# A change to a kernel

A Trainium2 kernel in raw Bass. Each change is traced through the code before it is run; then its result is given, and at the end why.

## The inputs

From the reference program:

~~~python
D_MODEL = 2048
BATCH = 1
SEQ = 512
DEPTH = 1
DEC_BATCH = 8
DEC_SEQ = 4
PAST_LEN = 2048
PAGE_SIZE = 128
D_MIX = D_MODEL
N_GROUPS = 4
D_GROUP = D_MIX // N_GROUPS
HEAD_DIM = 64
N_HEADS_FOX = D_GROUP // HEAD_DIM
N_HEADS_SB = D_GROUP // HEAD_DIM
POOL_WINDOWS = (2, 4, 8, 16)
POOL_MAX = max(POOL_WINDOWS)
POOL_CH = D_GROUP // len(POOL_WINDOWS)
CONV_W = 4
LRU_BLOCKS = 8
LRU_BLOCK_DIM = D_GROUP // LRU_BLOCKS
LRU_C = 8.0
D_FF = 4 * D_MODEL
D_IN = 9 * D_GROUP + N_HEADS_FOX
QBLOCK = 128
FORGET_BIAS = 2.0
EPS = 1e-6
kernel_name = 'hybrid_pool_rglru_fox_stickbreak_step'
~~~

The reference program's inputs, by name, type and shape:

~~~text
x_prompt: float32 [1, 512, 2048]
x_sample: float32 [8, 4, 2048]
cache_fox_kv: float32 [1, 160, 128, 2, 8, 64]
cache_fox_logf: float32 [1, 160, 128, 8]
cache_sb_kv: float32 [1, 160, 128, 2, 8, 64]
state_pool: float32 [1, 8, 15, 512]
state_conv: float32 [1, 8, 3, 512]
state_lru: float32 [1, 8, 512]
page_table: int32 [8, 16]
norm1_g: float32 [1, 2048]
w_in: float32 [1, 2048, 4616]
pool_w: float32 [1, 4, 128, 128]
pool_scale: float32 [1, 512]
conv_w: float32 [1, 4, 512]
conv_b: float32 [1, 512]
lru_wa: float32 [1, 8, 64, 64]
lru_ba: float32 [1, 512]
lru_wx: float32 [1, 8, 64, 64]
lru_bx: float32 [1, 512]
lru_lambda: float32 [1, 512]
fox_bf: float32 [1, 8]
fox_q_g: float32 [1, 64]
fox_k_g: float32 [1, 64]
out_g: float32 [1, 2048]
w_out: float32 [1, 2048, 2048]
norm2_g: float32 [1, 2048]
w_up: float32 [1, 2048, 8192]
w_down: float32 [1, 8192, 2048]
~~~

## The kernel

This version passes the check below. Parts that the changes do not touch are left out, as marked.

~~~python
from contextlib import ExitStack
import numpy as np
import concourse.bass as bass
from concourse import mybir
F32 = mybir.dt.float32
F32R = mybir.dt.float32r
I32 = mybir.dt.int32
ALU = mybir.AluOpType
ACT = mybir.ActivationFunctionType
AX_X = mybir.AxisListType.X
P = 128
D_MODEL, D_GROUP, D_FF = 2048, 512, 8192
SEQ, DEC_BATCH, DEC_SEQ = 512, 8, 4
NEW = DEC_BATCH * DEC_SEQ
TOK = SEQ + NEW
HALF = TOK // 2
EXTRA = 92
THIRD = HALF - EXTRA
SPAN = HALF + EXTRA
PAGE, PAST = 128, 2048
PAGES = PAST // PAGE
POOL_PAGES = 160
HEADS, HEAD_DIM = 8, 64
PAIRS = HEADS // 2
KEYS = PAST + NEW
KT = D_MODEL // P
GT = D_GROUP // P
ROWS = 32
POOL_MAX, CONV_W = 16, 4
LRU_C = 8.0
EPS = 1e-6
MASKED = -1.0e30
CHUNK = 2048
IN_GROUPS, OUT_GROUPS, FF_CHUNKS = 9, 4, 16
C_IN = 1
C_OUT = C_IN + 4 * IN_GROUPS
# ... lines 37 to 44 stand in the diff
for _name, _n in _W:
    PARAM[_name] = _at
    _at += _n
N_PARAM = _at
_K = [("ident", P), ("ones", P), ("same_head", P), ("fox_mask", P), ("sb_mask", P),
      ("pool_rec", GT * POOL_MAX), ("minus_one", 1)]
CONST, _at = {}, 0
for _name, _n in _K:
    CONST[_name] = _at
    _at += _n
N_CONST = _at
_D = [("fox_new", DEC_BATCH * NEW), ("sb_new", DEC_BATCH * NEW), ("own_head", D_GROUP), ("spread", P),
      ("before", P), ("after", P), ("same_row", P), ("query", DEC_SEQ)]
DCONST, _at = {}, 0
for _name, _n in _D:
    DCONST[_name] = _at
    _at += _n
N_DCONST = _at
def build_step(nc, xT, weights, w_early, params, consts, dconsts, pool_w, lru_w, state_pool,
               state_conv, state_lru, fox_k, fox_v, sb_k, sb_v, logf_cache, page_rows, page_ids,
               y_out, kv_out, logf_out, pool_p, conv_p, lru_p, pool_s, conv_s, lru_s, part):
    ctx = ExitStack()
    BASE = 16512
    A_CONST = BASE
    A_RAW = A_CONST + 8192 + 4096 + 2176
    A_PROJ = A_RAW + 6 * CHUNK * 4
    SLOT = GT * TOK * 4
    A_ACT = A_PROJ + IN_GROUPS * SLOT
    A_END = 229344
    def at(name, shape, dt, offset):
        return nc.alloc_sbuf_tensor_at(name, shape, dt, offset=offset)
    class Region:
        def __init__(self, start, end):
            self.next, self.end = start, end
        def take(self, name, shape, dt=F32):
            size = int(np.prod(shape[1:])) * 4
            t = at(name, shape, dt, self.next)
            self.next += (size + 31) // 32 * 32
            assert self.next <= self.end, (name, self.next, self.end)
            return t
    r = Region(A_CONST, A_CONST + 8192)
    const = r.take("const", [P, N_CONST])
    par = r.take("par", [P, N_PARAM])
    logit = r.take("logit", [HEADS, TOK])
    derived = r.take("derived", [P, 24])
    idx = r.take("idx", [P, 8], I32)
    ids = r.take("ids", [1, DEC_BATCH * PAGES], I32)
    stat = r.take("stat", [P, 2, 4])
    dstat = r.take("dstat", [P, 24])
    top = r.take("top", [1, P])
    r.end += 4096
    xh = [r.take(f"xh{i}", [P, HALF]) for i in range(X_SLOTS - 1)]
    r = Region(A_RAW, A_PROJ)
    w_raw = [r.take(f"w_raw{i}", [P, CHUNK]) for i in range(2)]
    w_hi = [r.take(f"w_hi{i}", [P, CHUNK], F32R) for i in range(2)]
    w_lo = [r.take(f"w_lo{i}", [P, CHUNK], F32R) for i in range(2)]
    proj = at("proj", [P, IN_GROUPS, GT, TOK], F32, A_PROJ)
    x_act = at("x_act", [P, KT, 2 * TOK], F32R, A_ACT)
    x_in = at("x_in", [P, KT, TOK], F32, A_PROJ + 5 * SLOT)
    r = Region(A_PROJ, A_PROJ + SLOT)
    n1_tmp = [r.take(f"n1_tmp{i}", [P, TOK]) for i in range(4)]
    r = Region(A_PROJ + FV * SLOT, A_PROJ + (FV + 1) * SLOT)
    psum_a = r.take("psum_a", [P, POOL_MAX + SEQ])
    psum_b = r.take("psum_b", [P, POOL_MAX + SEQ])
    pseq_a = r.take("pseq_a", [P, DEC_BATCH, POOL_MAX - 1 + DEC_SEQ])
    pseq_b = r.take("pseq_b", [P, DEC_BATCH, POOL_MAX - 1 + DEC_SEQ])
    pool_w_sb = r.take("pool_w_sb", [P, GT, P])
    r = Region(A_PROJ + SQ * SLOT, A_PROJ + (SQ + 1) * SLOT)
    ext_pool = r.take("ext_pool", [P, GT, DEC_BATCH, POOL_MAX - 1 + DEC_SEQ])
    pool_d = [r.take(f"pool_d{i}", [P, TOK]) for i in range(2)]
    ext_conv = r.take("ext_conv", [P, GT, DEC_BATCH, CONV_W - 1 + DEC_SEQ])
    r = Region(A_PROJ + SK * SLOT, A_PROJ + (SK + 1) * SLOT)
    lx = r.take("lx", [P, TOK])
    lr = r.take("lr", [P, TOK])
    li = r.take("li", [P, TOK])
    la = r.take("la", [P, TOK])
    r = Region(A_PROJ + SV * SLOT, A_PROJ + (SV + 1) * SLOT)
    lm = r.take("lm", [P, TOK])
    lru_w_sb = r.take("lru_w_sb", [P, 2, GT, P])
    seq_a = r.take("seq_a", [P, DEC_BATCH, DEC_SEQ + 1])
    seq_u = r.take("seq_u", [P, DEC_BATCH, DEC_SEQ + 1])
    seq_h = r.take("seq_h", [P, DEC_BATCH, DEC_SEQ + 1])
    h0 = r.take("h0", [P, GT, DEC_BATCH])
    last_h = r.take("last_h", [P, GT])
    seq_last = r.take("seq_last", [P, GT, DEC_BATCH])
    r = Region(A_PROJ + G_LRU * SLOT, A_PROJ + (G_LRU + 1) * SLOT)
    sq_tmp = r.take("sq_tmp", [P, TOK])
    rs_tmp = r.take("rs_tmp", [P, TOK])
    y_sum = r.take("y_sum", [P, TOK])
    y_rs = r.take("y_rs", [P, TOK])
    r = Region(A_RAW, A_PROJ)
    k_ring = r.take("k_ring", [P, 4, 4, PAIRS, PAGE])
    decay = r.take("decay", [P, 2, PAGE * 4 + NEW])
    dconst = r.take("dconst", [P, N_DCONST])
    pc = r.take("pc", [P, SEQ])
    c_prompt = r.take("c_prompt", [HEADS, SEQ])
# ... lines 141 to 153 stand in the diff
    pts = r.take("pts", [P, SEQ])
    pt_new = r.take("pt_new", [NEW, P])
    r = Region(A_PROJ + SV * SLOT, A_PROJ + (SV + 1) * SLOT)
    d_p = r.take("d_p", [P, PAGE * 4 + NEW])
    d_l = r.take("d_l", [P, PAGE * 4 + NEW])
    pt_t = r.take("pt_t", [P, 4, P])
    o_own = r.take("o_own", [P, D_GROUP])
    d_r = at("d_r", [P, PAGE * 4 + NEW], F32, A_CONST + 8192 + 4096)
    hid = at("hid", [P, 2, GT, 2 * TOK], F32R, A_PROJ)
    x_res = at("x_res", [P, KT, TOK], F32, A_PROJ + 4 * SLOT)
    r = Region(A_PROJ + 8 * SLOT, A_ACT)
    n2_tmp = [r.take(f"n2_tmp{i}", [P, TOK]) for i in range(4)]
    r = Region(A_CONST + 8192, A_RAW)
    sum_tmp = [r.take(f"sum_tmp{i}", [P, TOK]) for i in range(2)]
    bank = ctx.enter_context(nc.psum_tensor("bank", [P, 8, 512], F32))
    spare = bank[:, 6:8, 0:HALF]
    def halves(x):
        return x.rearrange("p (h t) -> p h t", h=2)
    def high_of(row):
        return halves(row[:, 0:2 * SPAN])[:, :, 0:HALF]
    def low_a(row):
        return halves(row[:, 0:2 * SPAN])[:, :, HALF:SPAN]
    def low_b(row):
        return halves(row[:, 2 * SPAN:])
    def tile_of(n):
        return 3 * (n % 2)
    def cc(name, a=0, n=1):
        return const[:, CONST[name] + a:CONST[name] + a + n]
    ident, ones, same_head = cc("ident", 0, P), cc("ones", 0, P), cc("same_head", 0, P)
    def dc(name, a=0, n=1):
        return dconst[:, DCONST[name] + a:DCONST[name] + a + n]
    def pcol(name, k=0):
        return par[:, PARAM[name] + k:PARAM[name] + k + 1]
    minus_one = const[0:1, N_CONST - 1:N_CONST]
    def sem(name):
        return ctx.enter_context(nc.semaphore(name))
    consts_in = sem("consts_in")
    x_loaded = [sem(f"x_loaded{i}") for i in range(4)]
    w_loaded = [sem(f"w_loaded{i}") for i in range(2)]
    w_high = sem("w_high")
    w_low = sem("w_low")
    strips = sem("strips")
    evac = sem("evac")
    extra = sem("extra")
    added = sem("added")
    squares = sem("squares")
    summed = sem("summed")
    sums_out = sem("sums_out")
    rstd = sem("rstd")
    normed = sem("normed")
    a_high = sem("a_high")
    a_low = sem("a_low")
# ... lines 206 to 268 left out
    xh_loaded = [sem(f"xh_loaded{i}") for i in range(X_SLOTS)]
    xh_summed = sem("xh_summed")
    xh_stored = [sem(f"xh_stored{i}") for i in range(X_SLOTS)]
# ... lines 272 to 280 left out
    d_shift = sem("d_shift")
    d_weight = sem("d_weight")
    d_part = sem("d_part")
    d_total = sem("d_total")
    d_scale = sem("d_scale")
    d_pt = sem("d_pt")
    d_ptsb = sem("d_ptsb")
# ... lines 288 to 291 left out
    xr_in = sem("xr_in")
# ... lines 293 to 299 left out
        def then(self, ins):
            ins.then_inc(self.s, 1)
            self.n += 1
            return self.n
        def wait(self, n=None):
# ... lines 305 to 309 left out
    def load_chunk(sp, c0, i=0, step=0):
# ... lines 311 to 338 left out
    def multiply_tile(pe, c0, n, per=0, i=0, step=0, split=None, between=None):
# ... lines 340 to 343 left out
        for k in range(KT):
            if split is not None:
                pe.wait_ge(a_low, split + k + 1)
# ... lines 347 to 351 left out
    def multiply_pair(pe, c0, n, split=None):
# ... lines 353 to 355 left out
        for m in range(2):
            pe.wait_ge(evac, n + m + 1)
            for k in range(2 * GT):
                if split is not None and m == 0:
                    pe.wait_ge(a_low, split + k + 1)
# ... lines 361 to 386 left out
    def square_tiles(act, src, t0, tiles, tmp, k0, ready):
        for t in tiles:
# ... lines 389 to 392 left out
            elif t0 > 0:
                act.wait_ge(a_low, k - 1)
            nc.scalar.activation(tmp[t % 2][:], src(t), ACT.Square).then_inc(squares, 1)
    def norm_act(act, own, src, jobs, tmp, k0, j0, ready, between=None, squared=False):
        for j, (t0, n) in enumerate(jobs):
# ... lines 398 to 405 left out
            nc.scalar.activation(rs, spare, ACT.Ln, scale=1.0 / (n * P), bias=EPS
# ... lines 407 to 409 left out
            nc.scalar.activation(rs, rs, ACT.Exp, scale=-0.5).then_inc(rstd, 1)
# ... lines 411 to 421 left out
    def norm_dve(dve, src, gain, jobs, tmp, k0, j0, between=None, summed_up=False):
        for j, (t0, n) in enumerate(jobs):
# ... lines 424 to 431 left out
            def low(t):
                dve.wait_ge(a_high, k0 + t + 1)
                low_parts(x_act[:, t], tmp[t % 2][:], a_low)
            for t in range(t0, t0 + n):
                if t >= t0 + 2:
                    dve.wait_ge(a_low, k0 + t - 1)
# ... lines 438 to 442 left out
            dve.wait_ge(a_low, k0 + t0 + n)
# ... lines 444 to 455 left out
    y_slot = [Y_FOX, Y_SB]
    K_Y, K_2, J_Y, J_2 = KT, KT + 2 * GT, 1, 3
    EARLY = [Y_POOL, Y_LRU]
# ... lines 459 to 478 left out
    def _(sp):
# ... lines 480 to 485 left out
        for c in range(2, C_OUT):
            load_chunk(sp, c)
            if c == 4:
                sp.wait_ge(a_low, KT)
# ... lines 490 to 495 left out
            if c == 12:
                sp.wait_ge(evac, 2 + 9)
                sp.dma_start(pool_p, proj[:, U_POOL, :, SEQ - POOL_MAX + 1:SEQ]).then_inc(src_out, 16)
                sp.dma_start(conv_p, proj[:, X_LRU, :, SEQ - CONV_W + 1:SEQ]).then_inc(src_out, 16)
# ... lines 500 to 525 left out
                for c in range(4):
                    page = sp.value_load(ids[0:1, PAGES * b + 4 * j + c:PAGES * b + 4 * j + c + 1], min_val=0,
                                         max_val=POOL_PAGES - 1)
                    if u >= 1 and j == 0 and c == 0:
                        sp.wait_ge(d_score, u)
                    sp.dma_start(k_ring[:, j, c].rearrange("p h k -> p (h k)"),
                                 (fox_k, sb_k)[x][bass.ds(page, 1)].rearrange("a p n -> (a p) n")
                                 ).then_inc(k_loaded[j], 16)
        def half(t, i):
            return t[:, i // 2, HALF * (i % 2):HALF * (i % 2) + HALF]
        def load_early_weights(t):
            if t >= 2:
                sp.wait_ge(wo_done, 2 * t - 2)
            sp.dma_start(wo[t % 2][:].rearrange("p k n -> p (k n)"), w_early[t]).then_inc(wo_loaded[t % 2], 16)
        def load_residual(i):
            if i >= X_SLOTS:
                sp.wait_ge(xh_stored[i % X_SLOTS], 16 * (i // X_SLOTS))
            sp.dma_start(xh[i % X_SLOTS][:], half(xT, i)).then_inc(xh_loaded[i % X_SLOTS], 16)
        def store_part(i):
            sp.wait_ge(xh_summed, i + 1)
            sp.dma_start(half(part, i), xh[i % X_SLOTS][:]).then_inc(xh_stored[i % X_SLOTS], 16)
        load_keys(0)
        for t in range(2):
            load_early_weights(t)
        for i in range(2):
            load_residual(i)
        sp.wait_ge(lf_rows, 1)
        for b in range(DEC_BATCH):
            r0 = ROWS * (b % 4) + ROWS - HEADS
            k0 = 4 * PAGE + DEC_SEQ * b
            sp.dma_start(decay[r0:r0 + HEADS, b // 4, k0:k0 + DEC_SEQ],
                         logit[:, SEQ + DEC_SEQ * b:SEQ + DEC_SEQ * b + DEC_SEQ]).then_inc(decay_in, 16)
        for u in range(2 * DEC_BATCH):
            if u + 1 < 2 * DEC_BATCH:
                load_keys(u + 1)
            if u >= 1:
                store_part(2 * u - 2)
                store_part(2 * u - 1)
                if u + 1 < KT:
                    load_early_weights(u + 1)
            if u + 1 < KT:
                load_residual(2 * u + 2)
                load_residual(2 * u + 3)
        store_part(UNITS - 2)
        store_part(UNITS - 1)
        for s in range(X_SLOTS):
            sp.wait_ge(xh_stored[s], 16 * ((UNITS - 1 - s) // X_SLOTS + 1))
        sp.wait_ge(kv_stored, 16 * 3)
        sp.wait_ge(outs, 16 * n_outs[0])
        sp.wait_ge(early_outs, 4 * 16)
        sp.wait_ge(src_out, 2 * 16)
        end_stage(sp, 2)
        load_chunk(sp, C_OUT)
        load_chunk(sp, C_OUT + 1)
        for q in range(4):
            sp.dma_start(x_res[:, 4 * q:4 * q + 4], part[:, 4 * q:4 * q + 4]).then_inc(xr_in, 16)
        with sp.Fori(0, (CHUNKS - C_OUT - 2) // 2) as i:
            load_chunk(sp, C_OUT + 2, i, 2)
            load_chunk(sp, C_OUT + 3, i, 2)
        for q in range(4):
            sp.wait_ge(added, KT * (FF_CHUNKS + 1) - KT + 4 * (q + 1))
            sp.dma_start(y_out[:, 4 * q:4 * q + 4], x_res[:, 4 * q:4 * q + 4]).then_inc(outs, 16)
            n_outs[0] += 1
        sp.wait_ge(outs, 16 * n_outs[0])
    @block.gpsimd
    def _(pool):
        own = Own(pool, pool_own)
        pool.wait_ge(consts_in, 32)
        pool.dma_start(idx[:], page_rows).then_inc(lf_gather, 16)
        pool.wait_ge(lf_gather, 16)
        own.then(nc.gpsimd.tensor_scalar(idx[:], idx[:], float(HEADS), par[:, PARAM["head_row"]:PARAM["head_row"] + 1],
                                         ALU.mult, ALU.add))
        pool.wait_ge(a_low, KT)
        PRE = POOL_MAX - 1
        own.then(nc.gpsimd.memset(psum_a[:, 0:POOL_MAX], 0.0))
        own.then(nc.gpsimd.memset(psum_b[:, 0:POOL_MAX], 0.0))
        pool.wait_ge(small_in, 16 * 5)
        pool.wait_ge(evac, 2 + 5)
        nc.gpsimd.tensor_copy(ext_pool[:, :, :, PRE:],
                              proj[:, U_POOL, :, SEQ:].rearrange("p g (b t) -> p g b t", b=DEC_BATCH)
                              ).then_inc(ext_ready, 1)
        for g in range(GT):
            w = 2 ** (g + 1)
            u = proj[:, U_POOL, g]
            if g >= 2:
                pool.wait_ge(spare_mm, SPARE["pool", g - 2] + 1)
            d = pool_d[g % 2]
            own.wait()
            own.then(nc.gpsimd.tensor_copy(psum_a[:, POOL_MAX:], u[:, 0:SEQ]))
            own.wait()
            pool.wait_ge(ext_ready, 2)
            own.then(nc.gpsimd.tensor_copy(pseq_a[:], ext_pool[:, g]))
            a, b, sa, sb_ = psum_a, psum_b, pseq_a, pseq_b
            for level in range(g + 1):
                back = 2 ** level
                own.wait()
                own.then(nc.gpsimd.tensor_tensor(b[:, POOL_MAX:], a[:, POOL_MAX:],
                                                 a[:, POOL_MAX - back:POOL_MAX + SEQ - back], ALU.add))
                lo = 2 * back - 1
                own.then(nc.gpsimd.tensor_tensor(sb_[:, :, lo:], sa[:, :, lo:], sa[:, :, lo - back:PRE + DEC_SEQ - back],
                                                 ALU.add))
                a, b, sa, sb_ = b, a, sb_, sa
            own.wait()
            own.then(nc.gpsimd.tensor_scalar(d[:, 0:SEQ], a[:, POOL_MAX:], 1.0 / w, None, ALU.mult))
            own.then(nc.gpsimd.tensor_scalar(d[:, SEQ:].rearrange("p (b t) -> p b t", b=DEC_BATCH), sa[:, :, PRE:],
                                             1.0 / w, None, ALU.mult))
            own.wait()
            own.then(nc.gpsimd.tensor_tensor(d[:, 0:POOL_MAX], a[:, POOL_MAX:2 * POOL_MAX],
                                             cc("pool_rec", g * POOL_MAX, POOL_MAX), ALU.mult))
# ... lines 635 to 649 left out
        def load_values(u):
            b, x = divmod(u, 2)
            for c in range(4):
                n = 4 * u + c
                for j in range(4):
                    page = pool.value_load(ids[0:1, PAGES * b + 4 * j + c:PAGES * b + 4 * j + c + 1], min_val=0,
                                           max_val=POOL_PAGES - 1)
                    if j == 0 and n >= V_SLOTS:
                        pool.wait_ge(d_av, n - V_SLOTS + 1)
                    pool.dma_start(v_ring[:, n % V_SLOTS, j],
# ... lines 660 to 666 left out
    def _(act):
        own = Own(act, act_own)
        def f(out, in_, func, **kw):
            return nc.scalar.activation(out, in_, func, **kw)
# ... lines 671 to 675 left out
        def softplus_lam():
# ... lines 677 to 679 left out
            own.then(f(e1, e1, ACT.Exp, scale=-1.0))
            own.wait()
            f(e1, e1, ACT.Ln, bias=1.0).then_inc(lam_ln, 1)
        def forget_log():
            lf_e = rs_tmp[0:HEADS]
            act.wait_ge(evac, 2 + 1)
            own.then(f(lf_e, logit[:], ACT.Abs, bias=par[0:HEADS, PARAM["fox_b"]:PARAM["fox_b"] + 1]))
            own.wait()
            own.then(f(lf_e, lf_e, ACT.Exp, scale=-1.0))
            own.wait()
            f(lf_e, lf_e, ACT.Ln, bias=1.0).then_inc(lf_ln, 1)
        def gate_exps(g):
# ... lines 692 to 695 left out
            for name, e, bias in (("a", lr, g), ("x", li, 4 + g)):
                act.wait_ge(spare_mm, SPARE[name, g] + 1)
                f(halves(e[:]), spare, ACT.Exp, scale=-1.0, bias=derived[:, bias:bias + 1]).then_inc(spare_read, 1)
        def gate_sigmoids(g):
            for n, e in enumerate((lr, li)):
# ... lines 701 to 703 left out
                f(e[:], e[:], ACT.Exp, scale=-1.0).then_inc(gates_sig, 1)
            act.wait_ge(gates_sig, 2 * g + 1)
            f(la[:], lr[:], ACT.Exp, scale=derived[:, 8 + g:9 + g]).then_inc(decay_act, 1)
            f(lm[:], lr[:], ACT.Tanh, scale=derived[:, 12 + g:13 + g]).then_inc(decay_act, 1)
        def input_scale(g):
            act.wait_ge(mult_sq, g + 1)
            f(lm[:], lm[:], ACT.Sqrt).then_inc(mult_ready, 1)
            act.wait_ge(evac, 2 + 1 + GT * G_LRU + g + 1)
            f(lr[:], proj[:, G_LRU, g], ACT.Square).then_inc(gelu_in, 1)
        def gelu_curve(g):
            act.wait_ge(gelu_arg, g + 1)
            f(lr[:], lr[:], ACT.Tanh, scale=0.7978845608028654).then_inc(gelu_tanh, 1)
        def pool_out(g):
            act.wait_ge(src_out, 32)
            act.wait_ge(spare_mm, SPARE["pool", g] + 1)
            f(halves(proj[:, Y_POOL, g]), spare, ACT.Copy, scale=pcol("pool_scale", g)).then_inc(spare_read, 1)
        def head_square(t):
# ... lines 721 to 725 left out
            f(sq_tmp[:], proj[:, (FQ, FK)[t // 4], t % 4], ACT.Square).then_inc(head_sq, 1)
        def head_root(t):
# ... lines 728 to 730 left out
            own.then(f(halves(rs_tmp[:]), spare, ACT.Ln, scale=1.0 / HEAD_DIM, bias=EPS))
            own.wait()
            f(rs_tmp[:], rs_tmp[:], ACT.Exp, scale=-0.5).then_inc(head_rs, 1)
        def early_root(p):
            act.wait_ge(y_mm, p + 1)
            f(halves(y_rs[:]), spare, ACT.Ln, scale=1.0 / D_GROUP, bias=EPS).then_inc(y_ln, 1)
            act.wait_ge(y_ln, p + 1)
            f(y_rs[:], y_rs[:], ACT.Exp, scale=-0.5).then_inc(y_root, 1)
        for c in range(C_OUT):
# ... lines 740 to 760 left out
            if c == 1 + GT * G_LRU:
                act.wait_ge(new_lf, 1)
            if c == 1 + GT * SQ:
# ... lines 764 to 786 left out
        def prompt_logs(i):
# ... lines 788 to 792 left out
            own.then(f(a, a, ACT.Exp, scale=-1.0))
            own.wait()
            f(a, a, ACT.Ln, bias=1.0).then_inc(s_ln, 1)
        def prompt_exp(i):
            n = (i % 4 + 1) * P
            act.wait_ge(f_max, i + 1)
            if i >= 2:
                act.wait_ge(f_pt, i - 1)
            f(pf[i % 2][:, 0:n], bank[:, 0, 0:n], ACT.Exp, bias=stat[:, i % 2, 0:1],
              accum_out=stat[:, i % 2, 1:2]).then_inc(f_exp, 1)
        def prompt_turned(k):
            n = (k % 4 + 1) * P
            act.wait_ge(s_pt, k + 1)
            if k >= 1:
                act.wait_ge(s_av, k)
            f(pts[:, 0:n], bank[:, 2, 0:n], ACT.Copy).then_inc(s_ptsb, 1)
        def prompt_weights(i):
            n = (i % 4 + 1) * P
            act.wait_ge(s_diff, i + 1)
            if i >= 2:
                act.wait_ge(s_pt, i - 1)
            f(ps[i % 2][:, 0:n], pa[i % 2][:, 0:n], ACT.Exp).then_inc(s_prob, 1)
        def prompt_out(k):
            h, q = divmod(k, 4)
            o = HEAD_DIM * ((h + 1) % 2)
            act.wait_ge(s_av, k + 1)
            f(proj[o:o + HEAD_DIM, Y_SB, h // 2, P * q:P * q + P], bank[o:o + HEAD_DIM, 3, P:2 * P], ACT.Copy
              ).then_inc(s_y, 1)
        def seq_exp(u):
            act.wait_ge(d_max, u // 2 + 1)
            if u >= 1:
                act.wait_ge(d_pt, u)
            own.then(f(d_p[:, 0:SEQ], bank[:, 4], ACT.Exp, bias=dstat[:, 2:3], accum_out=dstat[:, 4:5]))
            f(d_p[:, SEQ:], bank[:, 5, 0:NEW], ACT.Exp, bias=dstat[:, 2:3], accum_out=dstat[:, 5:6]
              ).then_inc(d_prob, 1)
        def seq_logs(u):
            act.wait_ge(d_score, u + 1)
            own.then(f(d_l[:, 0:SEQ], bank[:, 4], ACT.Abs))
            own.then(f(d_l[:, SEQ:], bank[:, 5, 0:NEW], ACT.Abs))
            own.wait()
            own.then(f(d_l[:], d_l[:], ACT.Exp, scale=-1.0))
            own.wait()
            f(d_l[:], d_l[:], ACT.Ln, bias=1.0).then_inc(d_ln, 1)
        def seq_weights(u):
            act.wait_ge(d_diff, u // 2 + 1)
            f(d_p[:], d_p[:], ACT.Exp).then_inc(d_prob, 1)
        def seq_turned(u):
            act.wait_ge(d_pt, u + 1)
            if u >= 1:
                act.wait_ge(d_av, 4 * u)
            own.then(f(pt_t[:], bank[:, 5].rearrange("p (j r) -> p j r", j=4), ACT.Copy))
            f(pt_new[:], bank[0:NEW, 6, 2 * P:3 * P], ACT.Copy).then_inc(d_ptsb, 1)
# ... lines 845 to 853 stand in the diff
                if not odd and u % 2 == 1:
                    seq_logs(u)
                if odd:
                    seq_turned(u)
                prompt_logs(i)
                if not odd and u % 2 == 0:
                    seq_exp(u)
                prompt_exp(i)
            if i >= 1:
                prompt_turned(i - 1)
            if i < UNITS:
                if odd:
                    seq_weight(u)
                elif u % 2 == 1:
                    seq_weights(u)
                prompt_weights(i)
            if i >= 1:
                prompt_out(i - 1)
        act.wait_ge(s_y, UNITS)
        end_stage(act, 2)
        norm_act(act, own, y_src, NORMY, n2_tmp, K_Y, J_Y, lambda e, t: None, lambda: high_part(act, C_OUT))
        for t in range(KT):
            c = C_OUT + t // 2
            if t % 2 == 0:
                high_part(act, c + 1)
            if t >= 2:
                act.wait_ge(added, t - 1)
            copy_extra(act, halves(sum_tmp[(T_OUT + t) % 2][:]), T_OUT + t, 4 * c + 2 * (t % 2) + 2)
            square_tiles(act, lambda t: x_res[:, t], 0, range(t, t + 1), n2_tmp, K_2,
                         lambda e, t: e.wait_ge(added, t + 1))
        norm_act(act, own, lambda t: x_res[:, t], NORM2, n2_tmp, K_2, J_2, None, squared=True)
        def up(c0, t0, h0_, slot, k0, i=0, step=0):
            hp = step // 2
            def high(j):
                act.wait_ge(sq_in, h0_ + j + 1 + hp * i)
                f(high_of(hid[:, slot, j]), halves(n2_tmp[2 + j % 2][:]), ACT.Copy).then_inc(hid_h, 1)
            for j in range(4):
                high_part(act, c0 + j + 1, i, step)
                if j >= 1:
                    high(j - 1)
                if j < 2:
                    act.wait_ge(added, k0 - 1 + j + 2 * step * i)
                else:
                    act.wait_ge(sq_in, h0_ + j - 1 + hp * i)
                copy_extra(act, halves(sum_tmp[(t0 + j) % 2][:]), t0 + j, 4 * (c0 + j) + 4 + 4 * step * i)
            high(3)
        def down(c0, t0, k0, i=0, step=0, last=False):
            per_k = 2 * step
            for j in range(4):
                if not (last and j == 3):
                    high_part(act, c0 + j + 1, i, step)
# ... lines 905 to 918 left out
    def _(dve):
        own = Own(dve, dve_own)
# ... lines 921 to 948 left out
        def convolve(g):
            if g == 0:
                dve.wait_ge(small_in, 16 * 5)
                dve.wait_ge(evac, 2 + 1 + GT * (X_LRU + 1))
                v.tensor_copy(ext_conv[:, :, :, PRE:], proj[:, X_LRU, :, SEQ:].rearrange("p g (b t) -> p g b t", b=DEC_BATCH)
# ... lines 954 to 958 left out
            x = proj[:, X_LRU, g]
# ... lines 960 to 1008 left out
        def gated_output(g):
            gate = proj[:, G_LRU, g]
# ... lines 1011 to 1018 left out
            v.scalar_tensor_tensor(out=proj[:, Y_LRU, g], in0=lr[:], scalar=0.5, in1=lx[:], op0=ALU.mult, op1=ALU.mult
                                   ).then_inc(lru_y, 1)
        def head_scale(t):
            x = proj[:, (FQ, FK)[t // 4], t % 4]
# ... lines 1023 to 1048 left out
        for c in range(C_OUT):
# ... lines 1050 to 1069 left out
            if c == 1 + GT * SK:
                dve.wait_ge(evac, 2 + 1 + GT * SK)
                v.tensor_scalar(proj[:, SQ], proj[:, SQ], HEAD_DIM ** -0.5, None, ALU.mult).then_inc(q_scaled, 1)
# ... lines 1073 to 1085 left out
        for x in range(2):
            for h in range(2):
                o = HEAD_DIM * h
                for a in range(PAIRS):
                    src = proj[o:o + HEAD_DIM, (FQ, SQ)[x], a, SEQ:].rearrange("p (b t) -> p b t", b=DEC_BATCH)
# ... lines 1091 to 1099 left out
        own.then(v.tensor_copy(dstat[:, 16:18], bank[:, 7, 0:2]))
        own.wait()
        for g in range(2):
            v.tensor_scalar(decay[:, g], decay[:, g], dstat[:, 16 + g:17 + g], -1.0, ALU.add, ALU.mult
# ... lines 1104 to 1115 left out
        def prompt_out(k):
# ... lines 1117 to 1119 left out
            v.tensor_copy(proj[o:o + HEAD_DIM, Y_FOX, h // 2, P * q:P * q + P], bank[o:o + HEAD_DIM, 3, 0:P]
                          ).then_inc(f_y, 1)
        def prompt_sums(i):
            n = (i % 4 + 1) * P
            a, z = pa[i % 2][:, 0:n], bank[:, 1, 0:n]
            dve.wait_ge(s_ln, i + 1)
            own.then(v.scalar_tensor_tensor(out=a, in0=z, scalar=0.0, in1=a, op0=ALU.max, op1=ALU.add))
            own.wait()
            own.then(v.tensor_tensor_scan(pc[:, 0:n][:, ::-1], ones[:, 0:1].to_broadcast([P, n]), a[:, ::-1], 0.0,
                                          ALU.mult, ALU.add))
            own.wait()
            v.tensor_tensor(a, z, pc[:, 0:n], ALU.subtract).then_inc(s_diff, 1)
        def prompt_prob(i):
            n = (i % 4 + 1) * P
            dve.wait_ge(f_exp, i + 1)
            own.then(v.reciprocal(stat[:, i % 2, 2:3], stat[:, i % 2, 1:2]))
            own.wait()
            v.tensor_scalar(pf[i % 2][:, 0:n], pf[i % 2][:, 0:n], stat[:, i % 2, 2:3], None, ALU.mult
                            ).then_inc(f_prob, 1)
        def seq_max(u):
            dve.wait_ge(d_score, u + 1)
            own.then(v.tensor_reduce(dstat[:, 0:1], bank[:, 4], AX_X, ALU.max, negate=True))
            own.then(v.tensor_reduce(dstat[:, 1:2], bank[:, 5, 0:NEW], AX_X, ALU.max, negate=True))
            own.wait()
            own.then(v.tensor_tensor(dstat[:, 2:3], dstat[:, 0:1], dstat[:, 1:2], ALU.min))
            own.wait()
            v.tensor_scalar(dstat[:, 3:4], dstat[:, 2:3], -1.0, None, ALU.mult).then_inc(d_max, 1)
        def seq_total(u):
            dve.wait_ge(d_prob, u + 1)
            own.then(v.tensor_tensor(dstat[:, 6:7], dstat[:, 4:5], dstat[:, 5:6], ALU.add))
        def seq_sums(u):
            dve.wait_ge(d_ln, u // 2 + 1)
            for t, z in ((slice(0, SEQ), bank[:, 4]), (slice(SEQ, SEQ + NEW), bank[:, 5, 0:NEW])):
                own.then(v.scalar_tensor_tensor(out=d_l[:, t], in0=z, scalar=0.0, in1=d_l[:, t], op0=ALU.max,
                                                op1=ALU.add))
            own.wait()
            own.then(v.tensor_tensor_scan(d_r[:, ::-1], ones[:, 0:1].to_broadcast([P, SEQ + NEW]), d_l[:, ::-1], 0.0,
                                          ALU.mult, ALU.add))
            own.wait()
            dve.wait_ge(d_pt, u)
            own.then(v.tensor_tensor(d_p[:, 0:SEQ], bank[:, 4], d_r[:, 0:SEQ], ALU.subtract))
            v.tensor_tensor(d_p[:, SEQ:], bank[:, 5, 0:NEW], d_r[:, SEQ:], ALU.subtract).then_inc(d_diff, 1)
        def seq_top(u):
            dve.wait_ge(d_stat, u // 2 + 1)
            own.then(v.tensor_reduce(top[:, 0:ROWS], bank[0:1, 4, 0:P].rearrange("p (j r) -> p r j", j=4), AX_X, ALU.max))
            own.wait()
            v.tensor_copy(top[:, ROWS:].rearrange("p (j r) -> p j r", j=3),
                          top[:, 0:ROWS].rearrange("p (j r) -> p j r", j=1).to_broadcast([1, 3, ROWS])).then_inc(d_top, 1)
        def seq_part(u):
            dve.wait_ge(d_weight, u + 1)
            own.wait()
            v.tensor_tensor(dstat[:, 7:8], dstat[:, 6:7], dstat[:, 8:9], ALU.mult).then_inc(d_part, 1)
# ... lines 1172 to 1178 stand in the diff
                v.tensor_scalar(dstat[:, 12:16], dc("query", 0, DEC_SEQ), dstat[:, 10:11], None, ALU.mult
                                ).then_inc(d_scale, 1)
            else:
                dve.wait_ge(d_weight, u + 1)
                v.tensor_scalar(dstat[:, 12:16], dc("query", 0, DEC_SEQ), dstat[:, 8:9], None, ALU.mult
                                ).then_inc(d_scale, 1)
        def seq_own(u):
            dve.wait_ge(d_av, 4 * u + 4)
            v.tensor_tensor(o_own[:], bank[:, 6], dc("own_head", 0, D_GROUP), ALU.mult).then_inc(d_own, 1)
        def seq_y(u):
            b, x = divmod(u, 2)
            dve.wait_ge(d_comb, u + 1)
            v.tensor_copy(proj[:, (Y_FOX, Y_SB)[x], :, SEQ + DEC_SEQ * b:SEQ + DEC_SEQ * b + DEC_SEQ],
                          bank[:, 6, 0:PAIRS * DEC_SEQ].rearrange("p (a t) -> p a t", a=PAIRS)).then_inc(d_y, 1)
        def early_sum(i):
            x = xh[i % X_SLOTS][:]
            dve.wait_ge(wo_done, i + 1)
            dve.wait_ge(xh_loaded[i % X_SLOTS], 16 * (i // X_SLOTS + 1))
            v.tensor_tensor(x, x, bank[:, 7, 0:HALF], ALU.add).then_inc(xh_summed, 1)
        for i in range(UNITS + 1):
            u, odd = divmod(i, 2)
            if i >= 1:
                early_sum(i - 1)
            if odd and u % 2 == 0:
                seq_top(u)
            if not odd and u >= 1:
                seq_own(u - 1)
            if not odd and u < 16 and u % 2 == 0:
                seq_max(u)
            if i < UNITS:
                prompt_max(i)
            if not odd and u >= 1:
                seq_y(u - 1)
            if i >= 1:
                prompt_turned(i - 1)
                prompt_out(i - 1)
            if not odd and u < 16 and u % 2 == 1:
                seq_sums(u)
            if i < UNITS:
                prompt_sums(i)
                if odd and u % 2 == 0:
                    seq_part(u)
                prompt_prob(i)
            if not odd and u < 16 and u % 2 == 0:
                seq_total(u)
            if odd:
                seq_scale(u)
        dve.wait_ge(f_y, UNITS)
        dve.wait_ge(d_y, 16)
        own.wait()
        end_stage(dve, 2)
        norm_dve(dve, y_src, lambda t: pcol("out_g", 2 * GT + t), NORMY, n2_tmp, K_Y, J_Y, lambda: low_part(dve, C_OUT))
# ... lines 1231 to 1279 left out
    def _(pe):
        mm = nc.tensor.matmul
        pe.wait_ge(consts_in, 32)
        norm_pe(pe, NORM1, n1_tmp, 0, 0)
        def small_product(use, w, x):
# ... lines 1285 to 1291 left out
            for h in range(2):
                ins = mm(spare[:, h], w, x[:, h * HALF:h * HALF + HALF], start=True, stop=True)
# ... lines 1294 to 1306 left out
        for c in range(C_OUT):
# ... lines 1308 to 1318 left out
            if c in EARLY_AT:
                pe.wait_ge(y_sq, EARLY_AT.index(c) + 1)
                pe.wait_ge(head_rs, c - HEAD_AT + 1)
                for h in range(2):
                    ins = mm(spare[:, h], ones, y_sum[:, h * HALF:h * HALF + HALF], start=True, stop=True)
# ... lines 1324 to 1340 left out
        mm(bank[:, 7, 0:2], dc("before", 0, P), decay[:, :, 4 * PAGE - 1], start=True, stop=True).then_inc(decay_carry, 1)
        pe.wait_ge(head_norm, 8)
        pe.wait_ge(q_scaled, 1)
        pe.wait_ge(c_ready, 1)
        pe.wait_ge(q_padded, 18)
        pe.wait_ge(decay_ready, 2)
        def scores(i):
            h, q = divmod(i, 4)
            n = P * (q + 1)
            o = [HEAD_DIM * (h % 2), HEAD_DIM * ((h + 1) % 2)]
            s = [bank[:, x, 0:n] for x in range(2)]
            if i >= 1:
                pe.wait_ge(f_exp, i)
            mm(s[0], ident[0:HEADS, h:h + 1].to_broadcast([HEADS, P]), c_prompt[:, 0:n], start=True, stop=False)
            if i >= 1:
                pe.wait_ge(s_diff, i)
            for x in range(2):
                rows = slice(o[x], o[x] + HEAD_DIM)
                mm(s[x], proj[rows, (FQ, SQ)[x], h // 2, P * q:P * q + P], proj[rows, (FK, SK)[x], h // 2, 0:n],
                   start=(x == 1), stop=False)
            for x in range(2):
                mm(s[x][:, P * q:n], ident, cc(("fox_mask", "sb_mask")[x], 0, P), start=False, stop=True
                   ).then_inc((f_score, s_score)[x], 1)
        def turn(k, x):
            pe.wait_ge((f_prob, s_prob)[x], k + 1)
            if x == 1:
                pe.wait_ge(f_ptsb, k + 1)
            elif k >= 1:
                pe.wait_ge(s_ptsb, k)
            src, n = (pf, ps)[x][k % 2], k % 4 + 1
            for j in range(n):
                ins = nc.tensor.transpose(bank[:, 2, P * j:P * j + P], src[:, P * j:P * j + P], ident)
            ins.then_inc((f_pt, s_pt)[x], 1)
        def weigh(k, x):
            h, q = divmod(k, 4)
            if x == 1:
                h ^= 1
            o = HEAD_DIM * (h % 2)
            if x == 0 and k >= 1:
                pe.wait_ge(f_y, k)
                pe.wait_ge(s_y, k)
            if x == 1:
                pe.wait_ge(s_ptsb, k + 1)
                pe.wait_ge(f_y, k + 1)
            for j in range(q + 1):
                ins = mm(bank[o:o + HEAD_DIM, 3, P * x:P * x + P], v_tok[x][:, j, HEAD_DIM * h:HEAD_DIM * h + HEAD_DIM],
                         (ptf, pts)[x][:, P * j:P * j + P], start=(j == 0), stop=(j == q))
            ins.then_inc((f_av, s_av)[x], 1)
        def seq_scores(u):
            b, x = divmod(u, 2)
            s, g = b % 4, b // 4
            if u >= 1:
# ... lines 1393 to 1398 stand in the diff
            if x == 0:
                rows = slice(ROWS * s, ROWS * s + ROWS)
                mm(new[3 * ROWS:], dc("spread", 3 * ROWS, ROWS)[rows], decay[rows, g, SEQ:], start=False, stop=False)
                mm(bank[:, 4], dc("spread", 0, P)[rows], decay[rows, g, 0:SEQ], start=True, stop=False)
            for a in range(PAIRS):
                mm(new[3 * ROWS:], q_pad[x][:, b, a], k_new[x][:, a], start=False, stop=(a == 3))
            for j in range(4):
                pe.wait_ge(k_loaded[j], 64 * (u + 1))
            for a in range(PAIRS):
                for j in range(4):
                    ins = mm(bank[ROWS * j:ROWS * j + ROWS, 4], q_pad[x][:, b, a], k_ring[:, j, :, a],
                             start=(x == 1 and a == 0), stop=(a == 3))
            ins.then_inc(d_score, 1)
        def seq_turn(u):
            pe.wait_ge(d_prob, u + 1)
            if u >= 1:
                pe.wait_ge(d_y, u)
            for c in range(4):
# ... lines 1417 to 1438 stand in the diff
                if c == 3:
                    mm(bank[3 * ROWS:, 6], pt_new[:, 3 * ROWS:], v_new[x][:], start=False, stop=False)
                for j in range(4):
                    ins = mm(bank[ROWS * j:ROWS * j + ROWS, 6], pt_t[:, c, ROWS * j:ROWS * j + ROWS], v_ring[:, (4 * u + c) % V_SLOTS, j],
                             start=(c == 0), stop=(c == 3))
                ins.then_inc(d_av, 1)
        def seq_combine(u):
            pe.wait_ge(d_own, u + 1)
            pe.wait_ge(d_scale, u + 1)
            for a in range(PAIRS):
                ins = mm(bank[:, 6, DEC_SEQ * a:DEC_SEQ * a + DEC_SEQ], o_own[:, P * a:P * a + P], dstat[:, 12:16],
                         start=True, stop=True)
            ins.then_inc(d_comb, 1)
        def early_product(i, part_):
            t, h = divmod(i, 2)
            if part_ == 0:
                pe.wait_ge(wo_loaded[t % 2], 16 * (t // 2 + 1))
                if i >= 1:
                    pe.wait_ge(xh_summed, i)
            for k in (2 * part_, 2 * part_ + 1):
                y = proj[:, EARLY[k // GT], k % GT, HALF * h:HALF * h + HALF]
                ins = mm(bank[:, 7, 0:HALF], wo[t % 2][:, k], y, start=(k == 0), stop=(k == 2 * GT - 1))
            if part_ == 3:
                ins.then_inc(wo_done, 1)
        pe.wait_ge(y_normed, 2 * GT)
        for i in range(UNITS + 1):
            u, odd = divmod(i, 2)
            if not odd and u < 16:
                seq_scores(u)
            if not odd and u >= 1:
                seq_combine(u - 1)
            if odd:
                seq_turn(u)
                if u % 2 == 0:
                    seq_stat(u)
            if i < UNITS:
                early_product(i, 0)
                scores(i)
            if i >= 1:
                turn(i - 1, 0)
            if i < UNITS:
                early_product(i, 1)
            if i >= 1:
                turn(i - 1, 1)
            if odd:
                seq_shift(u)
            if i < UNITS:
                early_product(i, 2)
            if i >= 1:
                weigh(i - 1, 0)
# ... lines 1489 to 1498 left out
        norm_pe(pe, NORMY, n2_tmp, K_Y, J_Y)
        for j in range(KT // 2):
            multiply_pair(pe, C_OUT + j, T_OUT + 2 * j, split=K_Y if j == 0 else None)
# ... lines 1502 to 1519 left out
def constants():
# ... lines 1521 to 1531 left out
    put("minus_one", np.full((P, 1), -1, np.float32))
# ... lines 1533 to 1546 left out
    put_d("after", ((i % ROWS == j % ROWS) & (i // ROWS > j // ROWS)).astype(np.float32))
    put_d("same_row", (i % ROWS == j % ROWS).astype(np.float32))
# ... lines 1549 to 1640 left out
~~~

## The check

Each version is built for the chip and then run in the instruction-level simulator with its race detector on. The run must end, and the outputs must be finite and agree with the reference within bounds. A version can fail by a data race, a semaphore race, a deadlock, NaN or inf, wrong values, a read of memory that it has not written, or a refusal by the build. The simulator fills memory that was never written with NaN and refuses most reads of bytes that still belong to an earlier tile.

## Change 1, to the kernel above

~~~diff
--- before.py
+++ after.py
@@ -37,8 +37,8 @@
 C_MLP = C_OUT + 2 * OUT_GROUPS
 CHUNKS = C_MLP + 8 * FF_CHUNKS
 U_POOL, X_LRU, G_LRU, FQ, FK, FV, SQ, SK, SV = range(9)
-Y_POOL, Y_LRU, Y_SB, Y_FOX = U_POOL, X_LRU, G_LRU, FQ
-V_SLOTS, X_SLOTS = 3, 6
+Y_POOL, Y_LRU, Y_SB, Y_FOX = U_POOL, X_LRU, SQ, FQ
+V_SLOTS, X_SLOTS = 4, 6
 _W = [("norm1", 16), ("norm2", 16), ("out_g", 16), ("pool_scale", 4), ("conv_w", 16), ("conv_b", 4),
       ("ba", 4), ("bx", 4), ("lam", 4), ("fox_q", 1), ("fox_k", 1), ("fox_b", 1), ("head_row", 1)]
 PARAM, _at = {}, 0
@@ -141,13 +141,14 @@
     xh.append(r.take("xh_last", [P, HALF]))
     r = Region(A_ACT, A_END)
     v_ring = r.take("v_ring", [P, V_SLOTS, 4, D_GROUP])
-    wo = [r.take(f"wo{i}", [P, 2 * GT, P]) for i in range(2)]
     v_tok = [r.take(f"v_tok{x}", [P, GT, D_GROUP]) for x in range(2)]
     q_pad = [r.take(f"q_pad{x}", [P, DEC_BATCH, PAIRS, ROWS]) for x in range(2)]
     v_new = [r.take(f"v_new{x}", [NEW, D_GROUP]) for x in range(2)]
     k_new = [r.take(f"k_new{x}", [P, PAIRS, NEW]) for x in range(2)]
     pf = [r.take(f"pf{i}", [P, SEQ]) for i in range(2)]
     pa = [r.take(f"pa{i}", [P, SEQ]) for i in range(2)]
+    r = Region(A_PROJ + G_LRU * SLOT, A_PROJ + (G_LRU + 1) * SLOT)
+    wo = [r.take(f"wo{i}", [P, 2 * GT, P]) for i in range(2)]
     r = Region(A_PROJ + FV * SLOT, A_PROJ + (FV + 1) * SLOT)
     ps = [r.take(f"ps{i}", [P, SEQ]) for i in range(2)]
     ptf = r.take("ptf", [P, SEQ])
@@ -845,9 +846,9 @@
         def seq_weight(u):
             act.wait_ge(d_shift, u + 1)
             if u % 2 == 0:
-                f(dstat[:, 8:9], bank[:, 6, 200:201], ACT.Exp, bias=dstat[:, 3:4]).then_inc(d_weight, 1)
+                f(dstat[:, 8:9], bank[:, 4, 200:201], ACT.Exp, bias=dstat[:, 3:4]).then_inc(d_weight, 1)
             else:
-                f(dstat[:, 8:9], bank[:, 6, 200:201], ACT.Exp, scale=-1.0).then_inc(d_weight, 1)
+                f(dstat[:, 8:9], bank[:, 4, 200:201], ACT.Exp, scale=-1.0).then_inc(d_weight, 1)
         for i in range(UNITS + 1):
             u, odd = divmod(i, 2)
             if i < UNITS:
@@ -1172,7 +1173,7 @@
         def seq_scale(u):
             if u % 2 == 0:
                 dve.wait_ge(d_total, u // 2 + 1)
-                own.then(v.reciprocal(dstat[:, 9:10], bank[:, 6, 202:203]))
+                own.then(v.reciprocal(dstat[:, 9:10], bank[:, 4, 202:203]))
                 own.wait()
                 own.then(v.tensor_tensor(dstat[:, 10:11], dstat[:, 8:9], dstat[:, 9:10], ALU.mult))
                 own.wait()
@@ -1393,6 +1394,7 @@
                 pe.wait_ge(d_prob, u)
             if u >= 1:
                 pe.wait_ge(d_ptsb, u)
+                pe.wait_ge(d_scale, u)
             new, mask = bank[:, 5, 0:NEW], dc(("fox_new", "sb_new")[x], NEW * b, NEW)
             mm(new[0:3 * ROWS], ident[:, 0:3 * ROWS], mask, start=True, stop=True)
             mm(new[3 * ROWS:], ident[:, 3 * ROWS:], mask, start=True, stop=False)
@@ -1417,22 +1419,20 @@
                 nc.tensor.transpose(bank[:, 5, P * c:P * c + P], d_p[:, P * c:P * c + P], ident)
             nc.tensor.transpose(bank[0:NEW, 6, 2 * P:3 * P], d_p[:, SEQ:], ident).then_inc(d_pt, 1)
         def seq_shift(u):
-            pe.wait_ge(d_ptsb, u + 1)
             if u % 2 == 0:
                 pe.wait_ge(d_top, u // 2 + 1)
-                mm(bank[:, 6, 200:201], top[:], minus_one, start=True, stop=True).then_inc(d_shift, 1)
+                mm(bank[:, 4, 200:201], top[:], minus_one, start=True, stop=True).then_inc(d_shift, 1)
             else:
                 pe.wait_ge(d_diff, u // 2 + 1)
-                mm(bank[:, 6, 200:201], dc("after", 0, P), d_r[:, 0:1], start=True, stop=True).then_inc(d_shift, 1)
+                mm(bank[:, 4, 200:201], dc("after", 0, P), d_r[:, 0:1], start=True, stop=True).then_inc(d_shift, 1)
         def seq_stat(u):
             pe.wait_ge(d_max, u // 2 + 1)
             nc.tensor.transpose(bank[0:1, 4, 0:P], dstat[:, 3:4], ident).then_inc(d_stat, 1)
         def seq_sum(u):
             pe.wait_ge(d_part, u // 2 + 1)
-            mm(bank[:, 6, 202:203], dc("same_row", 0, P), dstat[:, 7:8], start=True, stop=True).then_inc(d_total, 1)
+            mm(bank[:, 4, 202:203], dc("same_row", 0, P), dstat[:, 7:8], start=True, stop=True).then_inc(d_total, 1)
         def seq_weigh(u):
             x = u % 2
-            pe.wait_ge(d_scale, u + 1)
             pe.wait_ge(d_ptsb, u + 1)
             for c in range(4):
                 pe.wait_ge(v_loaded[c], 64 * (u + 1))
~~~

### Trace

1. The diff in order.
- Constants: `Y_SB` goes from `G_LRU` (slot 2) to `SQ` (slot 6). `V_SLOTS` goes from 3 to 4.
- SBUF: `wo0` and `wo1` leave the `A_ACT` region for the `G_LRU` slot. `v_ring` grows.
- ACT: `seq_weight` reads bank 4 column 200 instead of bank 6.
- DVE: `seq_scale` takes the reciprocal of bank 4 column 202.
- PE: `seq_scores` gains `pe.wait_ge(d_scale, u)`. `seq_shift` and `seq_sum` write bank 4. `seq_shift` loses its `d_ptsb` wait, and `seq_weigh` loses its `d_scale` wait.

2. Space. One `v_ring` slot is 4·512·4 = 8192 bytes. The two `wo` tiles are 2·8·128·4 = 8192 bytes, so the `A_ACT` region's total is unchanged. SLOT = 4·544·4 = 8704, so 8192 bytes of `wo` fit in slot 2. No assertion fires here.

3. The V ring. With four slots, (4u + c) % 4 = c. For u = 0 the chunks n = 0..3 need no wait. For u = 1, c = 0, n = 4, the wait is `d_av` ≥ 1, which chunk 0 of u = 0 raises after reading slot 0. For u = 15, c = 3, n = 63, it is `d_av` ≥ 60, and the 60th increment is chunk 59, also slot 3. The reuse distance agrees with the modulus. The increments of `v_loaded` are left out.

4. Odd u, `seq_shift` into bank 4 column 200. Does it destroy scores still wanted? `pe.wait_ge(d_diff, u // 2 + 1)` is met by the last DVE instruction of `seq_sums`, which follows the bank 4 subtraction in the DVE queue. The Trainium skill's PSUM page calls that queue strict FIFO. The ACT reads of bank 4 in `seq_logs` precede `d_ln`, on which `seq_sums` waits. The old contents are dead, and the dropped `d_ptsb` wait guarded only the bank 6 use.

5. Even u. `seq_turn` waits `d_prob` ≥ u+1, which is incremented after the second Exp of `seq_exp`, so both reads of the scores have gone by. `seq_stat` then transposes to row 0, columns 0:128. `seq_top` reads it and leads to `d_top`, and `seq_shift` waits for that. ACT reads column 200 and raises `d_weight`. DVE's `seq_part` waits for `d_weight` and raises `d_part`, and only then does `seq_sum` write column 202. `start=True` clears bits in the bank, not data, and each product here is a single complete group. No two engines meet in bank 4 here.

6. Reuse of bank 4 by the next scores. For u = 1, `pe.wait_ge(d_scale, 1)` covers the read of column 202 by `seq_scale(0)`. For odd u, `seq_scale` waits `d_weight`, so ACT's read of column 200 precedes `d_scale`. At u = 15 the wait is for 15 and the producer is `seq_scale(14)`. Can the new wait form a cycle? `seq_scale(u-1)` sits at the end of DVE trip 2u-1 and needs PE work of that trip (`scores`, `seq_sum`), all issued before PE's trip 2u. The exact call order in lines 1489 to 1498 is left out, but no printed line makes that trip need `seq_scores(u)`. The `d_scale` removed from `seq_weigh` protected bank 6 columns 200 and 202, which are no longer used. `seq_combine` still waits `d_scale` before reading `dstat[:, 12:16]`.

7. `Y_SB` in the SQ slot during attention. ACT's `prompt_out(k)` writes `proj[o:o + HEAD_DIM, Y_SB, h // 2, P * q:...]` with o = 64·((h+1)%2). `scores(k)` reads the stickbreak query at the very same rows and columns, and no other unit reads that block. For k = 0 that is rows 64:128, pair 0, columns 0:128. For k = 5 (h = 1, q = 1) it is rows 0:64, columns 128:256. The write waits `s_av` ≥ k+1, far after the scores. The decode columns from 512 on are copied to `q_pad` before attention (`pe.wait_ge(q_padded, 18)`), and `seq_y` writes them after `d_comb`. In-place reuse is ordered here.

8. `wo` in slot 2. Slot 2 also holds `sq_tmp`, `rs_tmp`, `y_sum` and `y_rs`, the last two used by the early norm. PE waits `y_normed` only before its attention loop, while SP issues `load_early_weights(0)` with no wait of its own for t < 2. Whether an earlier SP wait covers `y_rs` lies in lines 500 to 525, which are left out. This stays open and carries no verdict.

9. Who next touches slot 6? `x_res = at("x_res", [P, KT, TOK], F32, A_PROJ + 4 * SLOT)` spans 16·544·4 = 34816 bytes, exactly four slots: 4, 5, 6, 7. Tiles 8 to 11 of `x_res` are byte for byte slot 6, the new `Y_SB`. At slot 2 the old `Y_SB` lay below `x_res`.

10. Is that load ordered after the last reading of y? SP runs `end_stage(sp, 2)`, two `load_chunk` calls, then for q = 0..3 `sp.dma_start(x_res[:, 4 * q:4 * q + 4], part[...])` with no printed wait. The trip q = 2 overwrites all of `Y_SB`. On the other engines, ACT does `end_stage(act, 2)` and only then `norm_act(act, own, y_src, NORMY, ...)`. DVE does likewise with `norm_dve`. By `y_slot = [Y_FOX, Y_SB]` these read slot 3 and slot 6. So the stage end comes before both the overwrite and the reads, and orders neither against the other.

11. Could `load_chunk(sp, C_OUT + 1)` delay SP past the norm? Its body is left out. Its target is one of two `w_raw` buffers, and these are the first two chunks of the stage, so buffer reuse points to chunks C_OUT-1 and C_OUT-2, finished before attention. ACT's `high_part(act, C_OUT)` comes inside the norm and consumes chunk C_OUT; a second buffer does not need it. `xr_in` tells readers that the load landed, and does not hold the load back. No printed line closes the question. DVE's gain step needs y after the square sums, rsqrt and gain chain, so its read comes well after SP can start the load.

12. Forecast. The bank 4 move and the V ring hold. The fault met first is the DMA into `x_res[:, 8:12]` over `Y_SB` while the output norm of ACT and DVE still reads it, with nothing ordering the two. The race detector should report it. Left to run, it would also spoil values, but the race is ranked first. Slot 2 for `wo` is a possible second race.

Verdict before the run: it fails with a data race (chance of passing: 6 in 100).

### Result

The version failed with a data race.

~~~text
RaceCondition: Single-core race (core 0)
READ(proj_69) without proper synchronization with prior op WRITE(x_res_133) that updates xr_in to 48, but this READ only waited on xr_in >= 0. The prior op is SDMA packets on HWDGE queue of SP (qSPDynamicHW) engines 0,1,2,3,4,5,6,7,8,9,10,11,12,13,14,15 (#409 on engine 0).
Prior Instruction I-4029 :  SP DMACopy out=[dt.float32@x_res_133_set+4352:[[8704, 128], [1, 2176]]] in=[dt.float32@part_set+4352:[[8704, 128], [1, 2176]]] queue=qSPDynamicHW mode=Copy oob_is_err=True cce_op=AluOpType.bypass single_packet=False ant_dge_precooked=True  update:S[xr_in]+=16
Current Instruction I-9110 : ACT Activation wait:S[a_low]>=19 out=[dt.float32@n2_tmp0_134_set:[[544, 128], [1, 544]]] in=[dt.float32@proj_69_set+13056:[[19584, 128], [1, 544]], 0, 1, 0] func=ActivationFunctionType.Square  update:S[squares]++1
~~~

## Trying a fix

Steps 9 to 11 found it. `xr_in` 48 is the q = 2 load on SP, at byte offset 4·4352 of slot 4's row. ACT's Square reads `proj` element 13056 = 6·2176, slot 6. SP needs a wait until `a_low` reaches `K_2` = 24.

~~~diff
--- before.py
+++ after.py
@@ -579,4 +579,5 @@
         load_chunk(sp, C_OUT)
         load_chunk(sp, C_OUT + 1)
+        sp.wait_ge(a_low, K_2)
         for q in range(4):
             sp.dma_start(x_res[:, 4 * q:4 * q + 4], part[:, 4 * q:4 * q + 4]).then_inc(xr_in, 16)
~~~

The eighth low part of the output norm brings `a_low` to 16 + 8 = 24, after the squares and the normalising reads of `Y_SB`. Chunks `C_OUT` and `C_OUT + 1` are already issued, so the norm's weight splits should not wait on SP and no cycle is likely. The remaining risks are a left-out early need for `x_res` or a third chunk, and `wo` over `y_rs`, which raised no earlier message. Chance of passing: 87 in 100.

The patched version passed the check.

The run confirms that `sp.wait_ge(a_low, K_2)` closes the reported race with no deadlock; the patched version was not run on a chip. It cures the fault and adds more order than needed: the loads for q = 0, 1 and 3 write slots 4, 5 and 7, hold no y, yet also wait, so their overlap with the norm is given up. A wait before the q = 2 load alone, with that load issued last, would keep it; any reader that counts `xr_in` in load order, in lines left out, would have to be checked for the new order. That `a_low` at 24 comes after the last read of `Y_SB` rests partly on left-out lines of `norm_dve`; the pass under the race detector bears it out. The change itself stays whole.

## Why change 1 failed

A load into bytes that still hold a live result has to be ordered after the result's last readers. The stage end comes before the load on SP and before the norm on ACT and DVE, so it orders neither against the other. Before the change `Y_SB` was `G_LRU`, slot 2, below `x_res`, and no load of this stage touched it.

A chip would likely be harmed (not run): the Trainium skill's architecture page calls unsynced concurrent access to the same memory a real hazard, and residual data could replace y before it is normed. The rule comes from the code and the message.

The trace in hindsight. The forecast was right, for the right cause. Steps 9 and 10 decided it, and both hold.

Step 11 rested partly on the left-out body of `load_chunk`; the message shows that no such delay orders the pair. Step 8 rested on left-out lines; the patched version keeps `wo` in slot 2 and passes, so the simulator finds no race there, which settles nothing about a chip. Step 6's bank 4 wait and step 3's four-slot ring also stand unchanged in the patched version.

To carry over. When a change moves a live result into another slot, list every later tile whose byte span overlaps that slot, and check that each write into the shared bytes is ordered after the result's last readers; a stage end before both the write and the reads orders neither against the other.
